# A change to a kernel

A Trainium2 kernel in raw Bass. Each change is traced through the code before it is run; then its result is given, and at the end why.

## The inputs

From the reference program:

~~~python
D_MODEL = 1024
BATCH = 1
SEQ = 512
DEPTH = 1
N_MIXERS = 2
N_ATTN_LAYERS = (DEPTH + N_MIXERS - 1) // N_MIXERS
N_FOURIER_LAYERS = DEPTH // N_MIXERS
N_DIFF_HEADS = 8
DIFF_HEAD_DIM = D_MODEL // N_DIFF_HEADS // 2
DIFF_V_DIM = 2 * DIFF_HEAD_DIM
Q_BLOCK = 128
N_FOURIER_GROUPS = 4
FOURIER_GROUP_DIM = D_MODEL // N_FOURIER_GROUPS
N_EXPERT_GROUPS = 4
EXPERTS_PER_GROUP = 4
N_EXPERTS = N_EXPERT_GROUPS * EXPERTS_PER_GROUP
EXPERT_TOP_K = 2
D_EXPERT = D_MODEL // 2
N_ADA = 6
ADA_INIT_SCALE = 0.5
EPS = 1e-6
DEPTH_2 = 2
N_ATTN_HEADS = 8
HEAD_DIM = D_MODEL // 16
ATTN_DIM = N_ATTN_HEADS * HEAD_DIM
FORGET_BIAS_MEAN = 3.0
POOL_WINDOWS = (2, 4, 8, 16)
N_POOL_GROUPS = len(POOL_WINDOWS)
POOL_GROUP_DIM = D_MODEL // 8
POOL_DIM = N_POOL_GROUPS * POOL_GROUP_DIM
EVEN_IN_DIM = 3 * ATTN_DIM + N_ATTN_HEADS + POOL_DIM
EVEN_MIX_DIM = ATTN_DIM + POOL_DIM
CONV_DIM = D_MODEL
CONV_WIDTH = 31
D_FF = 2816
FFN_CONV_WIDTH = 3
N_EVEN = (DEPTH_2 + 1) // 2
def setup_inputs(seed=0):
    out = dict(first_inputs(seed))
    for name, value in second_inputs(seed + 1).items():
        if name != "x":
            out[name + "_2"] = value
    return out
def setup_inputs(seed=0):
    import zlib
    import numpy as np
    out = dict(_drawn_inputs(seed))
    spreads = {}
    factors = {'norm_mix': 5.969,
     'norm_ffn': 4.306,
     'attn_lam_q1': 200.0,
     'attn_lam_k1': 53.16,
     'attn_lam_q2': 8.0,
     'attn_lam_k2': 8.0,
     'attn_subln': 6.316,
     'router_group_b': 8.0,
     'router_expert_b': 8.0,
     'even_q_norm_g_2': 6.118,
     'even_k_norm_g_2': 4.964,
     'odd_dw_b_2': 3.254,
     'odd_ln_b_2': 6.627,
     'ffn_conv_b_2': 3.172}
    for name, (base, spread) in spreads.items():
        noise = np.random.default_rng([zlib.crc32(name.encode()), seed]).standard_normal(out[name].shape)
        drawn = base * np.exp(spread * noise) if base else spread * noise
        out[name] = __import__('jax').numpy.asarray(drawn.astype(out[name].dtype))
    for name, factor in factors.items():
        out[name] = (out[name] * factor).astype(out[name].dtype)
    return out
~~~

## The kernel

This version passes the check below. Parts that the changes do not touch are left out, as marked.

~~~python
from contextlib import ExitStack
import concourse.bass as bass
from concourse import mybir
F32 = mybir.dt.float32
F32R = mybir.dt.float32r
I32 = mybir.dt.int32
U32 = mybir.dt.uint32
ALU = mybir.AluOpType
ACT = mybir.ActivationFunctionType
AX = mybir.AxisListType
P = 128
T = 512
NT = T // P
D = 1024
KC = D // P
H = 8
# ... lines 17 to 19 left out
FE = 512
FEC = FE // P
FF = 2816
FC = FF // P
WIN = (2, 4, 8, 16)
TAPS = 31
SLOTS = 4
AHEAD = 2
RING = 12
PARTS_M = 6
# ... lines 30 to 41 left out
LAST_FIRST = [KC - 1, KC - 2] + list(range(KC - 2))
# ... lines 43 to 82 left out
class Stream:
    def __init__(self, sem, name, src, raw, hi, lo, loaded=None, before=0):
        self.src, self.raw, self.hi, self.lo = src, raw, hi, lo
        self.loaded = [sem(f"{name}_loaded{s}") for s in range(SLOTS)] if loaded is None else loaded
        self.before = before
        self.hi_done = sem(f"{name}_hi_done")
        self.lo_done = sem(f"{name}_lo_done")
        self.used = sem(f"{name}_used")
    def load(self, sp, i, c, src_i=None):
        s = c % SLOTS
        j = i if src_i is None else src_i
        src = self.src[j:j + 1, s] if isinstance(j, int) else self.src[bass.ds(j, 1), s]
        sp.wait_ge(self.lo_done, i * SLOTS + (c + 1))
        sp.dma_start(self.raw[:, s, :], src).then_inc(self.loaded[s], 16)
    def split_hi(self, act, i, c):
        s = c % SLOTS
        act.wait_ge(self.loaded[s], i * 16 + (self.before + 16 * (c // SLOTS + 1)))
        act.wait_ge(self.used, i * SLOTS + (c + 1))
        act.activation(self.hi[:, s, :], self.raw[:, s, :], ACT.Copy).then_inc(self.hi_done, 1)
    def split_lo(self, dve, i, c):
        s = c % SLOTS
        dve.wait_ge(self.hi_done, i * SLOTS + (c + 1))
        dve.tensor_tensor(self.lo[:, s, :], self.raw[:, s, :], self.hi[:, s, :].bitcast(F32),
                          ALU.subtract).then_inc(self.lo_done, 1)
    def ready(self, pe, i, c):
        pe.wait_ge(self.lo_done, i * SLOTS + (SLOTS + c + 1))
    def multiplied(self, eng, i, c):
        eng.wait_ge(self.used, i * SLOTS + (SLOTS + c + 1))
    def parts(self, c, k, n=P):
        s = c % SLOTS
        return self.hi[:, s, k * n:(k + 1) * n], self.lo[:, s, k * n:(k + 1) * n]
class ExpertStream:
    def __init__(self, sem, src, ring, hi, lo, loaded):
        self.src, self.ring, self.hi, self.lo = src, ring, hi, lo
# ... lines 117 to 119 left out
        self.used = sem("m_used")
    def load(self, sp, base, i, c):
        sp.wait_ge(self.lo_done, base + (c + 1))
        src = self.src[i:i + 1, c] if isinstance(i, int) else self.src[bass.ds(i, 1), c]
        sp.dma_start(self.ring[:, c], src).then_inc(self.loaded[c][0], 16)
    def split_hi(self, act, base, lap, c):
        loaded, before = self.loaded[c % RING]
        act.wait_ge(loaded, lap * 16 + (before + 16 * (c // RING + 1)))
        act.wait_ge(self.used, base + (c + 1))
        act.activation(self.hi[c % PARTS_M], self.ring[:, c % RING], ACT.Copy).then_inc(self.hi_done, 1)
    def split_lo(self, dve, base, c):
        dve.wait_ge(self.hi_done, base + (c + 1))
        dve.tensor_tensor(self.lo[c % PARTS_M], self.ring[:, c % RING], self.hi[c % PARTS_M].bitcast(F32),
                          ALU.subtract).then_inc(self.lo_done, 1)
    def ready(self, pe, base, c):
        pe.wait_ge(self.lo_done, base + (RING + c + 1))
    def multiplied(self, eng, base, c):
        eng.wait_ge(self.used, base + (PARTS_M + c + 1))
    def parts(self, c, k, n):
        return self.hi[c % PARTS_M][:, k * n:(k + 1) * n], self.lo[c % PARTS_M][:, k * n:(k + 1) * n]
def build(nc, a, out):
    ctx = ExitStack()
    with ctx:
# ... lines 143 to 149 left out
        with ExitStack() as st:
            h_hi = sb("h_hi", [P, KC, T], F32R, stack=st)
            h_lo = sb("h_lo", [P, KC, T], F32R, stack=st)
# ... lines 153 to 156 left out
        with ExitStack() as st:
            tmp = sb("tmp", [P, 4, T], stack=st)
# ... lines 159 to 169 left out
        gain_e = sb("gain_e", [P, KC])
# ... lines 171 to 173 left out
        std, rstd = junk[:, 0], junk[:, 1]
# ... lines 175 to 192 left out
        o_ssq, o_std, o_r = o_roots[:, 0], o_roots[:, 1], o_roots[:, 2]
# ... lines 194 to 206 left out
        with ExitStack() as st:
            a_hi = sb("a_hi", [P, KC, T], F32R, stack=st)
            a_lo = sb("a_lo", [P, KC, T], F32R, stack=st)
            v2 = sb("v2", [P, NT, T], stack=st)
# ... lines 211 to 215 left out
            wf_hi = sb("wf_hi", [P, KC, H], F32R, stack=st)
            wf_lo = sb("wf_lo", [P, KC, H], F32R, stack=st)
            nck = sb("nck", [P, 4, T], stack=st)
            qk2 = sb("qk2", [P, 2, 2, T], stack=st)
            sq2 = sb("sq2", [P, 2, T], stack=st)
            negc = sb("negc", [P, T], stack=st)
            r_kept = const[:, CONST["before"].start:CONST["before"].start + T]
            sel = const[:, CONST["before"].start:CONST["dist"].stop].rearrange("p (h c) -> p h c", h=H)
            pt2 = sb("pt2", [P, 2, NT, P], stack=st)
# ... lines 225 to 230 stand in the diff
        with ExitStack() as st:
            with ExitStack() as st2:
                act_out = sb("act_out", [P, KC, T], stack=st2)
            blocks = act_out[:].rearrange("p k (n c) -> p (k n) c", c=32)
            c_lo = sb("c_lo", [P, KC, T], F32R, stack=st)
# ... lines 236 to 244 left out
        with ExitStack() as st:
# ... lines 246 to 252 left out
            rms_t = e_x0[:, 0:4 * P].rearrange("p (n c) -> p n c", n=4)
            gain_sq = e_x0[:, 4 * P:4 * P + 32 * KC].rearrange("p (k c) -> p k c", k=KC)
# ... lines 255 to 270 left out
            gates = sb("gates", [P, 2, NT], stack=st)
# ... lines 272 to 295 left out
        ps = ctx.enter_context(nc.psum_tensor("ps", [P, 8, T], F32))
        SSQ, RB, FIRST = 7, 6, 4
# ... lines 298 to 313 left out
        R_AT = 2 * P
# ... lines 315 to 320 left out
        def C(name, i=0, w=None):
            s = CONST[name]
            return const[:, s] if w is None else const[:, s.start + i:s.start + i + w]
        def PR(name, i=0, w=None):
            s = PARAM[name]
            return param[:, s] if w is None else param[:, s.start + i:s.start + i + w]
# ... lines 327 to 336 left out
        sb_ = Stream(sem, "b", a["w_b"], raw, w_hi, w_lo, in_late, 16 * KC)
        fetched = [sem(f"fetched{s}") for s in range(2)]
        sm = ExpertStream(sem, a["w_m"], ring, [w_hi[:, s] for s in range(SLOTS)] + [m_hi[:, s] for s in range(PARTS_M - SLOTS)],
# ... lines 340 to 345 left out
        x_new, sq_done, sq_free = sems("x_new sq_done sq_free")
        std_done, rstd_done, rms_step, rb_done = sems("std_done rstd_done rms_step rb_done")
# ... lines 348 to 353 left out
        o_std_done, o_r_done, o_scaled, o_tr = sems("o_std_done o_r_done o_scaled o_tr")
        h_turned, h_tok_done, shift_done, h_stored, router_mm = sems("h_turned h_tok_done shift_done h_stored router_mm")
        wr_step, bias_mm, gain_diag_done, shift_in, std_split = sems("wr_step bias_mm gain_diag_done shift_in std_split")
        route, route_sel, route_exp, rounds_done = sems("route route_sel route_exp rounds_done")
# ... lines 358 to 364 left out
        y_evicted, scattered, y_free, y_added, y_turned = sems("y_evicted scattered y_free y_added y_turned")
        y_loaded = in_ada
        late_step, late_hi_done, late_lo_done = lam_step, std_split, route_sel
        out_sem = sem("out_sem")
        w2_in, b_sq, b_ms, b_ln, b_rt, qk_new = sems("w2_in b_sq b_ms b_ln b_rt qk_new")
# ... lines 370 to 375 stand in the diff
        c_stored, c_spread = in_c, y_loaded
        win_step, mix_step, mixed_done, pool_mm = sems("win_step mix_step mixed_done pool_mm")
        g_ck, g_nck, g_s, g_free, g_nm, g_exp, g_r, g_p = sems(
            "g_ck g_nck g_s g_free g_nm g_exp g_r g_p")
        g_tr, g_pt, g_o, g_hi, g_lo = sems("g_tr g_pt g_o g_hi g_lo")
# ... lines 381 to 389 left out
        def shifted_rows(p, g, first, sets):
            n = SHIFTS * (sets - 1) + T
            rows = glu[32 * g:32 * (g + 1), p, first:first + n]
# ... lines 393 to 395 left out
        def _(sp):
# ... lines 397 to 475 left out
            sp.wait_ge(x_new, 5 * KC)
            sp.dma_start(taps_w[:], a["taps_w"]).then_inc(taps_in, 16)
            def shift_rows_of(q, p, first, sets, groups=GROUPS):
                sp.wait_ge(glu_done, q + 3)
                for g in range(groups):
                    sp.dma_start(*shifted_rows(p, g, first, sets)).then_inc(shifted_in[p], 16)
# ... lines 482 to 496 left out
            for n, m in enumerate(LAST_FIRST):
                sp.wait_ge(x_new, 6 * KC + n + 1)
# ... lines 499 to 501 left out
        def _(act):
            norm = [0]
            def rms_square(n, j, k, ready=None, src=x, sem=x_new):
                if j == 0:
                    sqrt_table()
                if ready is not None:
                    act.wait_ge(sem, ready + j + 1)
# ... lines 509 to 518 stand in the diff
                for j, k in enumerate(order):
                    rms_square(n, j, k, ready, src, sem)
            def gained_hi(k, f, ready):
                act.wait_ge(x_new, ready + k + 1)
                act.activation(h_hi[:, k], x[:, k], ACT.Copy, scale=PR("ffn_norm", f * KC + k, 1)).then_inc(hhi_done, 1)
            def split_and_square(stream, i, c0, blocks, n, ready, done=0, behind=None, gain=None):
                for c in range(KC + 1):
                    if done <= c < blocks:
                        stream.split_hi(act, i, c0 + c + AHEAD)
                    if c:
                        if gain is not None:
                            gained_hi(c - 1, gain, ready)
                        rms_square(n, c - 1, c - 1, ready)
                    if behind is not None and c in behind:
                        behind[c]()
            def rms_std(n):
                act.wait_ge(sq_free, 4 + KC * (n + 1))
                act.activation(std, ps[:, sum_bank(n), 0:P], ACT.Sqrt, bias=C("eps"), scale=1.0 / D).then_inc(std_done, 1)
            def hi_parts(at, bias=None, after={}):
                for k in range(KC):
                    act.wait_ge(t_done, at + k + 1)
                    if bias is None:
                        ins = act.activation(h_hi[:, k], tmp[:, k % 4], ACT.Copy)
                    else:
                        ins = act.activation(h_hi[:, k], tmp[:, k % 4], ACT.Identity, bias=bias(k))
                    ins.then_inc(hhi_done, 1)
                    if k in after:
                        sb_.split_hi(act, 0, after[k])
# ... lines 547 to 552 left out
            for k in range(KC):
                if k == KC // 2:
                    act.wait_ge(in_x1, 16)
                act.wait_ge(sq_free, k + 1)
                act.activation(tmp[:, k % 4], x[:, k], ACT.Square).then_inc(sq_done, 1)
# ... lines 558 to 560 left out
            for k in range(KC):
                act.wait_ge(t_done, k + 1)
                act.activation(h_hi[:, k], tmp[:, k % 4], ACT.Identity, bias=mod[:, k:k + 1]).then_inc(hhi_done, 1)
                sa.split_hi(act, 0, k + 1)
            def stage_bias(h):
                if h >= 2:
                    act.wait_ge(s_free, NT * (h - 1))
                act.activation(hd_bias[:, h % 2], C("dist"), ACT.Copy, scale=C("slope", h, 1)).then_inc(hd_ready, 1)
# ... lines 569 to 671 left out
            for t in range(NT):
                act.wait_ge(h_turned, t + 1)
                act.activation(h_tok[:, t].rearrange("p (b c) -> p b c", b=2), ps[:, turned_at(t):turned_at(t) + 2], ACT.Copy,
                               scale=r_tok[:, t:t + 1]).then_inc(h_tok_done, 1)
# ... lines 676 to 691 left out
            def evict_y(base, c, n, s, bank=5):
                sm.multiplied(act, base, c)
                act.wait_ge(y_free, n + 1)
                act.activation(e_y[s][:].rearrange("p (b c) -> p b c", b=2), ps[:, bank:bank + 2], ACT.Copy).then_inc(y_evicted, 1)
            def expert_act(r, e, s):
# ... lines 697 to 711 left out
                if last:
                    act.wait_ge(y_evicted, n + 1)
                    act.activation(late_hi[0], e_y[0][:], ACT.Copy).then_inc(late_hi_done, 1)
            with act.Fori(0, n_rounds) as r:
                base, lap = r * (12 * NE), r * NE
                act.wait_ge(late_hi_done, r + NT)
                for c in range(AHEAD_M):
                    sm.split_hi(act, base, lap, c)
                    if c == 1:
                        act.wait_ge(first_turned, r + 2)
                        act.activation(e0_hi[:, 0:KC // 2].rearrange("p k c -> p (k c)"), ps[:, FIRST], ACT.Copy).then_inc(first_hi, 1)
                act.wait_ge(e_turned, r * NE + 3)
                act.activation(e0_hi[:, KC // 2:].rearrange("p k c -> p (k c)"), ps[:, FIRST + 1], ACT.Copy).then_inc(e_hi_done, 1)
                for c in range(8):
                    sm.split_hi(act, base, lap, c + AHEAD_M)
# ... lines 727 to 735 left out
            act.activation(late_hi[1], e_y[1][:], ACT.Copy).then_inc(late_hi_done, 1)
            sqrt_table()
            sb_.split_hi(act, 0, 0)
            squares_of_both(KC)
            act.wait_ge(rms_step, 2)
            act.activation(std, rms_t[:, 0], ACT.Sqrt, bias=C("eps2"), scale=1.0 / D).then_inc(std_done, 1)
            act.activation(rms_t[:, 1], ps[:, SSQ, 0:P], ACT.Sqrt, bias=C("eps"), scale=1.0 / D).then_inc(std_done, 1)
# ... lines 743 to 757 stand in the diff
                sb_.multiplied(act, 0, (K2 if key else Q2) + 3 * i)
                if i:
                    act.wait_ge(qk_new, 2 * i + key - 1)
                act.activation(sq2[:, key], ps[:, bank], ACT.Square).then_inc(b_sq, 1)
            def ln_qk(i, key):
                act.wait_ge(b_ms, 2 * i + key + 1)
                bank = SSQ if i else 2 + key
                act.activation(sq2[:, key], ps[:, bank], ACT.Ln, bias=C("eps")).then_inc(b_ln, 1)
            def exp_qk(i, key):
                act.wait_ge(b_ln, 2 * i + key + 1)
                act.activation(sq2[:, key], sq2[:, key], ACT.Exp, scale=-0.5).then_inc(b_rt, 1)
            def evict_u(i):
                sb_.multiplied(act, 0, U2 + 3 * i)
                act.activation(u2[:, i, 16:], ps[:, 1], ACT.Copy).then_inc(u2_done, 1)
            def pooled_hi(g):
                act.wait_ge(pool_mm, g + 1)
                act.activation(a_hi[:, NG + g], ps[:, SSQ], ACT.Copy, scale=PR("pool_scale", g, 1)).then_inc(hhi_done, 1)
            def first_neg_c():
                act.wait_ge(g_ck, 1)
                act.activation(nck[:, 0], ps[:, 0], ACT.Copy).then_inc(g_nck, 1)
            def g_exps(g):
                n = (head_step(g)[2] + 1) * P
                act.wait_ge(g_nm, g + 1)
                act.activation(tmp[:, g % 4, 0:n], tmp[:, g % 4, 0:n], ACT.Exp, bias=at_nm[:, g % 2, 0:1],
# ... lines 782 to 789 left out
            def g_out_hi(both):
                i, q = both // NT, both % NT
                act.wait_ge(g_o, both + 1)
                act.activation(a_hi[:, i, q * P:(q + 1) * P], ps[:, RB, 0:P], ACT.Copy).then_inc(g_hi, 1)
            act.wait_ge(f_step, 2)
            act.activation(fl[:, 2], fl[:, 1], ACT.Exp, scale=-1.0).then_inc(f_exp, 1)
# ... lines 796 to 845 left out
            def ffn_act(f, n, t_at, i0, c0):
                rms_std(n)
                sb_.split_hi(act, i0, c0 + AHEAD)
                def up(it, first):
                    for c in range(SLOTS):
# ... lines 851 to 855 left out
                        act.activation(tmp[:, c], ps[:, c], ACT.Identity,
                                       scale=PR_at("ffn_w", it, 6, 3 * p + (f * 2 + val) * 3 * FC + 2),
# ... lines 858 to 879 left out
            def conv_act(it, first, last=False):
                for c in range(SLOTS):
                    if first and c == 1:
                        sb_.split_hi(act, 22, 2 + c + AHEAD)
                    if c % 2:
# ... lines 885 to 894 left out
                        act.activation(part[:, p], glu[:, p, 0:T], ACT.Identity, bias=PR_at("dw_b", it, 2, p),
                                       scale=PR_at("dw_w", it, 2 * TAPS, p * TAPS)).then_inc(prod_done, 1)
                        for j in range(1, POOL_TAPS):
# ... lines 898 to 901 left out
                            act.activation(prod[:, n % 4], glu[:, p, j:j + T], ACT.Copy,
                                           scale=PR_at("dw_w", it, 2 * TAPS, p * TAPS + j)).then_inc(prod_done, 1)
# ... lines 904 to 930 left out
        def _(pe):
            def rms_sum(n, k, src=None):
                pe.wait_ge(sq_done, KC * n + k + 1)
                sum_of(tmp[:, k % 4] if src is None else src[:, k], 0, k == 0, k == KC - 1, bank=sum_bank(n))
            def sum_of(sq, at, first, end, by=None, bank=SSQ, free=True):
                for t in range(NT):
                    last = pe.matmul(ps[32 * t:32 * (t + 1), bank, at:at + P], ones[:, 0:32] if by is None else by, sq[:, t * P:(t + 1) * P],
                                     start=first, stop=end, skip_group_check=True, tile_position=(0, 32 * t))
                if free:
                    last.then_inc(sq_free, 1)
            def rms_three(n, j):
                if j == SUMMED - 1:
                    pe.wait_ge(sq_free, 4 + KC * n + SUMMED)
                    sum_of(squares_of(n), 0, True, False, bank=sum_bank(n), free=False)
                elif j >= SUMMED:
                    pe.wait_ge(sq_done, KC * n + j + 1)
                    sum_of(tmp[:, j % 4], 0, False, j == KC - 1, bank=sum_bank(n))
            def spread(rows, bank, done=rb_done):
                for t in range(NT):
                    last = pe.matmul(ps[:, bank, t * P:(t + 1) * P], C("pick", t * P, P), rows, start=True, stop=True,
                                     skip_group_check=True)
                last.then_inc(done, 1)
            def unread(n, bank=2):
                for _ in range(n):
                    pe.matmul(ps[:, bank], C("ident"), const[:, 0:T], start=True, stop=True, skip_group_check=True)
            def rms_sums(n, src=None, first=0):
                for k in range(first, KC):
                    if k == KC - 1:
                        unread(1)
                    rms_sum(n, k, src)
                unread(2)
                pe.wait_ge(rstd_done, n + 1)
                spread(rstd, RB)
                unread(4)
            def parts_made(k, at):
                pe.wait_ge(hlo_done, at + k + 1)
            def product(dst, w, k, first, last, src_hi=None, src_lo=None):
                hi, lo = w
                a_hi = h_hi[:, k] if src_hi is None else src_hi
                a_lo = h_lo[:, k] if src_lo is None else src_lo
                pe.matmul(dst, hi, a_hi, start=first, stop=False, skip_group_check=True)
                pe.matmul(dst, hi, a_lo, start=False, stop=False, skip_group_check=True)
                return pe.matmul(dst, lo, a_hi, start=False, stop=last, skip_group_check=True)
            def two_products(i, c, banks, at=None, stream=sb_, between=None, src=None):
                stream.ready(pe, i, c + 1)
                for k in range(KC):
                    if between is not None:
                        between(k)
                    if at is not None and at(k) is not None:
                        parts_made(k, at(k))
                    for n in range(2):
                        last = product(ps[:, banks + n], stream.parts(c + n, k), k, k == 0, k == KC - 1,
# ... lines 983 to 994 stand in the diff
            for k in range(KC):
                rms_sum(0, k)
            pe.wait_ge(rstd_done, 1)
            spread(rstd, RB)
            for k in range(KC):
                sa.ready(pe, 0, k)
                parts_made(k, 0)
                if k == 0:
                    pe.wait_ge(rb_copied, 1)
                for b in range(2 * NT):
                    last = product_t(ps[:, b], sa.parts(k, b // NT, T), k, b % NT, k == 0, k == KC - 1)
                    if k == KC - 1 and b < 2 * NT - 1:
                        last.then_inc(v_mm, 1)
                last.then_inc(sa.used, 1)
            def qk_part(c, bank, half):
                if half == 0:
                    sa.ready(pe, 0, c)
                    if c > KC + 2:
                        pe.wait_ge(acc_free, c - KC)
                for k in range(KC // 2 * half, KC // 2 * (half + 1)):
                    last = product(ps[:, bank], sa.parts(c, k), k, k == 0, k == KC - 1)
                if half:
                    last.then_inc(sa.used, 1)
# ... lines 1018 to 1080 left out
            pe.matmul(ps[:, RB, LAM_AT:LAM_AT + 2], ones[0:DH, :], lam_prod[0:DH, :], start=True, stop=True,
                      skip_group_check=True).then_inc(lam_mm, 1)
# ... lines 1083 to 1179 left out
            def slots_of(made):
                pe.wait_ge(onehot_done, made)
                for b in range(2 * NT):
                    last = pe.matmul(ps[:, SSQ, 0:NE * FIELDS], onehot[:, b // NT, b % NT],
                                     tok_table[:, b].rearrange("p e f -> p (e f)"), start=(b == 0), stop=(b == 2 * NT - 1),
                                     skip_group_check=True)
# ... lines 1186 to 1207 left out
            def expert_in(base, c0, bank, second_half=None, src=None, between=None):
                x_hi, x_lo = src or (e_hi, e_lo)
                for b in range(4):
# ... lines 1211 to 1215 left out
                    for j in range(2):
                        hi, lo = sm.parts(c0 + b, j, FE)
# ... lines 1218 to 1228 left out
            def expert_down(base, c0, n, bank=5, src=None, turned_in=None):
# ... lines 1230 to 1233 left out
                for f in range(FEC):
# ... lines 1235 to 1237 left out
                    for half in range(2):
                        hi, lo = sm.parts(c0 + f, half, T)
                        dst = ps[:, bank + half]
# ... lines 1241 to 1243 left out
                    last.then_inc(sm.used, 1)
# ... lines 1245 to 1255 left out
            pe.sem_inc(sm.used, PARTS_M)
# ... lines 1257 to 1276 left out
            pe.wait_ge(sm.used, n_rounds * (12 * NE) + PARTS_M)
            pe.sem_inc(sb_.used, SLOTS)
            pe.wait_ge(y_evicted, n_rounds * NE + 1)
            pe.wait_ge(y_added, NT)
            for k in LAST_FIRST:
                for t in range(NT):
# ... lines 1283 to 1315 stand in the diff
                    last = product(ps[:, bank], sb_.parts(c, k), k, k == 0, k == KC - 1)
                if k1 == KC:
                    last.then_inc(sb_.used, 1)
# ... lines 1319 to 1324 stand in the diff
                        pe.wait_ge(qk_new, 2 * i - 1)
                in_part(Q2 + 3 * i, 3 if i else SSQ, k0, k1)
            def k_part(i, k0, k1):
                if k0 == 0:
                    sb_.ready(pe, 0, K2 + 3 * i)
                    if i:
                        pe.wait_ge(qk_new, 2 * i)
                    else:
                        pe.wait_ge(x_new, 3 * KC)
                in_part(K2 + 3 * i, 5, k0, k1)
            def u_part(i, k0, k1):
                if k0 == 0:
                    sb_.ready(pe, 0, U2 + 3 * i)
                    if i:
                        pe.wait_ge(u2_done, i)
                    else:
                        pe.wait_ge(v2_done, NT)
                in_part(U2 + 3 * i, 1, k0, k1)
            def mean_square(i, key):
# ... lines 1344 to 1350 left out
                bank = SSQ if i else 2 + key
                pe.matmul(ps[:, bank], C("pair"), sq2[:, key], start=True, stop=True, skip_group_check=True).then_inc(b_ms, 1)
# ... lines 1353 to 1358 left out
            def running_sum():
                pe.wait_ge(f_step, 4)
                first = True
                for t in range(NT):
                    for j in range(t + 1):
                        last = pe.matmul(ps[:, RB, (NT + t) * H:(NT + t + 1) * H], C("upto") if j == t else ones[:],
                                         fl[:, 4, j * H:(j + 1) * H], start=first, stop=(j == t), skip_group_check=True)
                        first = False
# ... lines 1367 to 1384 left out
            def g_scores(both):
# ... lines 1386 to 1396 left out
                for j in range(2):
                    pe.matmul(ps[:, 2 * j, q * P:(q + 1) * P], C("ident"), C("causal"), start=False, stop=True,
                              skip_group_check=True).then_inc(g_s, 1)
# ... lines 1400 to 1545 left out
            def taps(it, p, last=False):
# ... lines 1547 to 1552 left out
                for n in range(sets):
                    for g in range(GROUPS):
                        done = pe.matmul(ps[32 * g:32 * (g + 1), 4 + p], blocks[:, at + (g * sets + n)],
                                         shifted[:, p, g, SHIFTS * n:SHIFTS * n + T], start=(n == 0), stop=(n == sets - 1),
                                         skip_group_check=True, tile_position=(0, 32 * g))
# ... lines 1558 to 1597 left out
        def _(dve):
# ... lines 1599 to 1601 left out
            def normalise(h_at, gain, bias=None, after={}):
                def chunk(k):
                    dve.scalar_tensor_tensor(out=tmp[:, k % 4], in0=x[:, k], scalar=gain(k), in1=ps[:, RB],
                                             op0=ALU.mult, op1=ALU.mult).then_inc(t_done, 1)
                def lo(k):
                    dve.wait_ge(hhi_done, h_at + k + 1)
                    if bias is None:
                        ins = dve.tensor_tensor(h_lo[:, k], tmp[:, k % 4], h_hi[:, k].bitcast(F32), ALU.subtract)
                    else:
                        ins = dve.scalar_tensor_tensor(out=h_lo[:, k], in0=tmp[:, k % 4], scalar=bias(k),
                                                       in1=h_hi[:, k].bitcast(F32), op0=ALU.add, op1=ALU.subtract)
                    ins.then_inc(hlo_done, 1)
                chunk(0)
                chunk(1)
                for k in range(KC):
                    lo(k)
                    if k + 2 < KC:
                        chunk(k + 2)
                    if k in after:
                        sb_.split_lo(dve, 0, after[k])
# ... lines 1622 to 1817 left out
                link(dve.tensor_copy(numbers[:, n // 2, n % 2], C("tok")))
            link(dve.tensor_scalar(numbers[:, 1, 1], C("tok"), float(T), None, ALU.add))
            for j in range(LATE):
                link(dve.tensor_scalar(dst_late[:, j:j + 1], C("tok")[:, 0:1], FAR, float(2 * T + j), ALU.mult, ALU.add))
# ... lines 1822 to 1927 left out
            def hidden_lo(n, hi=hid_hi[:], lo=hid_lo[:]):
                dve.wait_ge(hid_hi_done, n + 1)
                dve.tensor_tensor(lo.rearrange("p f c -> p (f c)"), ps[:, 4], hi.bitcast(F32).rearrange("p f c -> p (f c)"),
                                  ALU.subtract).then_inc(hid_lo_done, 1)
# ... lines 1932 to 1938 left out
            def expert_dve(r, e):
# ... lines 1940 to 1942 left out
                for c in range(8, 20):
                    if not last or c + AHEAD_M < 24:
                        sm.split_lo(dve, base, c + AHEAD_M)
# ... lines 1946 to 1959 left out
                slots_wanted()
            dve.sem_inc(hid_done, 1)
            dve.sem_inc(hid_lo_done, 1)
            dve.sem_inc(e_lo_done, 1)
            dve.wait_ge(rounds_done, 1)
# ... lines 1965 to 1970 stand in the diff
                dve.wait_ge(slot_idx, r * 3 + 1)
                dve.scalar_tensor_tensor(out=slot_rows_f[:], in0=over(slot_table[:, :, 2], 1, [P, 2, NE]), scalar=-4096.0,
                                         in1=slot_table[:, :, 0:2].rearrange("p e f -> p f e"), op0=ALU.mult, op1=ALU.add)\
                   .then_inc(slot_idx, 1)
# ... lines 1975 to 1981 stand in the diff
                sm.split_lo(dve, base, 1)
                sm.split_lo(dve, base, 2)
                dve.wait_ge(e_hi_done, r * NE + 1)
                dve.tensor_tensor(e0_lo[:, KC // 2:].rearrange("p k c -> p (k c)"), ps[:, FIRST + 1],
                                  e0_hi[:, KC // 2:].bitcast(F32).rearrange("p k c -> p (k c)"), ALU.subtract).then_inc(e_lo_done, 1)
                sm.split_lo(dve, base, 3)
                for c in range(4, 8 + AHEAD_M):
                    sm.split_lo(dve, base, c)
# ... lines 1990 to 1995 left out
            dve.wait_ge(sm.lo_done, n_rounds * (12 * NE) + RING)
# ... lines 1997 to 2005 left out
            for j in range(LATE):
                dve.tensor_tensor(onehot[:, j], over(token_at[:, j], 2, [P, NT, P]), over(C("iota"), 1, [P, NT, P]),
                                  ALU.is_equal).then_inc(late_lo_done, 1)
            for j in range(LATE):
                dve.wait_ge(late_hi_done, n_rounds + (NT + j))
# ... lines 2011 to 2022 stand in the diff
            dve.tensor_tensor(rms_t[:, 0], ps[:, SSQ, P:2 * P], rms_t[:, 3], ALU.add).then_inc(rms_step, 1)
            dve.wait_ge(std_done, 3)
# ... lines 2025 to 2034 stand in the diff
            for k in range(KC):
                dve.scalar_tensor_tensor(out=x[:, k], in0=x[:, k], scalar=PR("norm_final", k, 1), in1=ps[:, RB - 1],
                                         op0=ALU.mult, op1=ALU.mult).then_inc(x_new, 1)
                if k == KC // 2:
                    sb_.split_lo(dve, 0, Q2 + 1)
# ... lines 2040 to 2044 left out
            dve.tensor_tensor(fl[:, 0].rearrange("p (t h) -> p t h", t=NT),
                              ps[:, RB, 0:NT * H].rearrange("p (t h) -> p t h", t=NT),
                              over(PR("b_f"), 1, [P, NT, H]), ALU.add).then_inc(mix_step, 1)
# ... lines 2048 to 2053 left out
            dve.scalar_tensor_tensor(out=fl[:, 4], in0=fl[:, 0], scalar=0.0, in1=fl[:, 3], op0=ALU.min,
                                     op1=ALU.subtract).then_inc(f_step, 1)
            dve.wait_ge(f_mm, V_MM + 3)
            dve.tensor_copy(cq[:].rearrange("p t h -> p (t h)"), ps[:, RB, NT * H:2 * NT * H]).then_inc(f_step, 1)
            sb_.split_lo(dve, 0, Q2 + 4)
            dve.wait_ge(f_mm, V_MM + 4)
            dve.tensor_scalar(negc[0:H], ps[0:H, RB], -1.0, None, ALU.mult).then_inc(negc_done, 1)
# ... lines 2061 to 2067 left out
            def mix(g):
                w = win[:, g]
                dve.wait_ge(win_step, (g + 1) * (g + 2) // 2)
                dve.tensor_tensor(fix16[:, g % 2], w[:, 16:32], C("invcount", 16 * g, 16), ALU.mult).then_inc(mix_step, 1)
                dve.scalar_tensor_tensor(out=w[:, 32:], in0=w[:, 32:], scalar=1.0 / WIN[g],
                                         in1=u2[:, g, 32:], op0=ALU.mult, op1=ALU.subtract).then_inc(mix_step, 1)
                dve.wait_ge(mix_step, 2 * g + 3)
                dve.tensor_tensor(w[:, 16:32], fix16[:, g % 2], u2[:, g, 16:32], ALU.subtract).then_inc(mixed_done, 1)
# ... lines 2076 to 2216 left out
            def taps_dve(it, p):
# ... lines 2218 to 2221 left out
                for n in range(DVE_TAPS):
# ... lines 2223 to 2229 left out
                    src = part[:, p:p + 1] if on and on not in before else acc
# ... lines 2231 to 2249 left out
            def last_taps():
# ... lines 2251 to 2253 left out
                for n in range(LAST_TAPS):
                    j = TAPS - LAST_TAPS + n
                    src, w, acc = glu[:, p, j:j + T], PR("dw_w", q * TAPS + j, 1), fresh[n % 2]
# ... lines 2257 to 2331 left out
        def _(pool):
# ... lines 2333 to 2411 left out
            def window(g, d):
                n, w = g * (g + 1) // 2 + d, 2 ** d
                src = u2[:, g] if d == 0 else win[:, g] if (g - d) % 2 else win_tmp[:]
# ... lines 2415 to 2567 left out
~~~

## The check

Each version is built for the chip and then run in the instruction-level simulator with its race detector on. The run must end, and the outputs must be finite and agree with the reference within bounds. A version can fail by a data race, a semaphore race, a deadlock, NaN or inf, wrong values, a read of memory that it has not written, or a refusal by the build. The simulator fills memory that was never written with NaN and refuses most reads of bytes that still belong to an earlier tile. The race detector takes semaphore waits and drains, with what follows from them, as order. Queue order serves between TensorE's matmuls and transposes, except in the row-tile case below; on another engine it does not order a compute instruction's write after an earlier compute instruction's read, whatever the distance. It also counts as data races, when nothing orders them, two engines on one PSUM bank and 32-partition quadrant, reads included; two matmuls from different row tiles of one tiling mode into one bank and quadrant; and two Pool instructions in which different Q7 cores both read or both write the same 16 partitions, the cores being counted from each operand's start partition. A wait on an engine's compute instruction covers its earlier compute instructions. Most reads of SBUF or PSUM bytes last written under another tensor's name are refused, padding included.

## Change 1, to the kernel above

~~~diff
--- before.py
+++ after.py
@@ -225,6 +225,7 @@
             fl = sb("fl", [P, 5, NT * H], stack=st)
             cq, fix16 = o_std, o_r.rearrange("p t h -> p (t h)").rearrange("p (n c) -> p n c", n=2)
             gain_q = o_ssq[:, 0, 0:1]
+            r2_tok = o_ssq[:, 1, 0:NT]
         with ExitStack() as st:
             gv_hi = sb("gv_hi", [P, FC, T], F32R, stack=st)
             gv_lo = sb("gv_lo", [P, FC, T], F32R, stack=st)
@@ -370,6 +371,7 @@
         v2_done, zeroed, u2_done = sems("v2_done zeroed u2_done")
         wf_hi_done, f_mm, f_copied = lam_e, v_mm, cond_done
         wf_done = sem("wf_done")
+        plain_hi, plain_lo, r2_mm = o_scaled, o_tr, route_exp
         f_step, f_exp = sems("f_step f_exp")
         negc_done, glu_zero = ones_done, rb_copied
         sel_done = sem("sel_done")
@@ -509,10 +511,23 @@
                 act.wait_ge(sq_free, KC * n + j + 1)
                 act.activation(tmp[:, j % 4], src[:, k], ACT.Square).then_inc(sq_done, 1)
             def squares_of_both(ready):
-                for j, k in enumerate(LAST_FIRST):
-                    act.wait_ge(x_new, ready + j + 1)
-                    act.wait_ge(sq_free, KC * 2 + max(4, 2 * j - 2))
-                    act.activation(tmp[:, j % 4], x[:, k], ACT.Square).then_inc(sq_done, 1)
+                def plain(k):
+                    act.wait_ge(x_new, ready + k + 1)
+                    act.activation(a_hi[:, k], x[:, k], ACT.Copy, scale=gain_e[:, k:k + 1]).then_inc(plain_hi, 1)
+                def square(k):
+                    act.wait_ge(sq_free, KC * 2 + max(4, 2 * k - 2))
+                    act.activation(tmp[:, k % 4], x[:, k], ACT.Square).then_inc(sq_done, 1)
+                for k in range(KC // 2):
+                    plain(k)
+                    square(k)
+                for k in range(KC // 2, KC):
+                    plain(k)
+                act.wait_ge(y_turned, KC)
+                sb_.split_hi(act, 0, 1)
+                for k in range(KC // 2, KC):
+                    square(k)
+                sb_.split_hi(act, 0, 2)
+                sb_.split_hi(act, 0, 3)
             def sqrt_table():
                 act.activation(scrap[:, 0:1], ones[:, 0:1], ACT.Sqrt)
             def rms_squares(n, ready=None, src=x, order=range(KC), sem=x_new):
@@ -743,15 +758,15 @@
             act.sem_inc(sq_done, KC)
             act.wait_ge(w2_in, 32)
             act.activation(wf_hi[:], w_f[:], ACT.Copy).then_inc(wf_hi_done, 1)
-            sb_.split_hi(act, 0, 1)
-            hi_parts(2 * KC, after={2: 2, 5: 3})
+            hi_parts(2 * KC)
             for c in range(Q2, Q2 + 3):
                 sb_.split_hi(act, 0, c)
+            act.wait_ge(rms_step, 3)
+            sb_.multiplied(act, 0, SLOTS - 1)
+            for t in range(NT):
+                act.activation(v2[:, t], ps[:, t], ACT.Copy, scale=r2_tok[:, t:t + 1]).then_inc(v2_done, 1)
             act.wait_ge(f_mm, V_MM + 1)
             act.activation(negc[0:H], ps[0:H, 4], ACT.Copy).then_inc(f_copied, 1)
-            sb_.multiplied(act, 0, SLOTS - 1)
-            for t in range(NT):
-                act.activation(v2[:, t], ps[:, t], ACT.Copy).then_inc(v2_done, 1)
             sb_.split_hi(act, 0, Q2 + 3)
             def square_qk(i, key):
                 bank = 5 if key else 3 if i else SSQ
@@ -983,12 +998,13 @@
                                        *(() if src is None else (src[0][:, k], src[1][:, k])))
                         if k == KC - 1:
                             last.then_inc(stream.used, 1)
-            def product_t(dst, w, k, t, first, last):
+            def product_t(dst, w, k, t, first, last, src=None):
                 hi, lo = w
+                x_hi, x_lo = src or (h_hi, h_lo)
                 tok = slice(t * P, (t + 1) * P)
-                pe.matmul(dst, h_hi[:, k, tok], hi, start=first, stop=False, skip_group_check=True)
-                pe.matmul(dst, h_lo[:, k, tok], hi, start=False, stop=False, skip_group_check=True)
-                return pe.matmul(dst, h_hi[:, k, tok], lo, start=False, stop=last, skip_group_check=True)
+                pe.matmul(dst, x_hi[:, k, tok], hi, start=first, stop=False, skip_group_check=True)
+                pe.matmul(dst, x_lo[:, k, tok], hi, start=False, stop=False, skip_group_check=True)
+                return pe.matmul(dst, x_hi[:, k, tok], lo, start=False, stop=last, skip_group_check=True)
             pe.sem_inc(sa.used, SLOTS)
             pe.sem_inc(sq_free, 4)
             pe.wait_ge(ones_done, 1)
@@ -1283,33 +1299,43 @@
                     pe.matmul(ps[:, k, t * P:(t + 1) * P], y_tok[:, 0, t, k * P:(k + 1) * P], C("ident"), start=(t == 0),
                               stop=False, is_transpose=True, skip_group_check=True)
             pe.wait_ge(late_lo_done, 3 + 2 * LATE)
-            for k in LAST_FIRST:
+            for k in range(KC):
                 for j in range(LATE):
                     for part in (late_hi, late_lo):
                         last = pe.matmul(ps[:, k], part[j][:, k * P:(k + 1) * P], onehot[:, j].rearrange("p t c -> p (t c)"),
                                          start=False, stop=(j == LATE - 1 and part is late_lo), skip_group_check=True)
                 last.then_inc(y_turned, 1)
-            pe.wait_ge(x_new, KC + 2)
-            for j, k in enumerate(LAST_FIRST):
-                pe.wait_ge(sq_done, 2 * KC + j + 1)
-                sum_of(tmp[:, j % 4], 0, j == 0, j == KC - 1)
-                sum_of(tmp[:, j % 4], P, False, j == KC - 1, gain_sq[:, k])
-            unread(2)
-            pe.wait_ge(rstd_done, 3)
-            spread(rstd, RB)
-            unread(2)
-            pe.wait_ge(wf_done, 1)
+            def sums_of_both(first):
+                for k in range(first, first + KC // 2):
+                    pe.wait_ge(sq_done, 2 * KC + k + 1)
+                    sum_of(tmp[:, k % 4], 0, k == 0, k == KC - 1)
+                    sum_of(tmp[:, k % 4], P, False, k == KC - 1, gain_sq[:, k])
             for c in range(SLOTS):
                 sb_.ready(pe, 0, c)
                 for k in (2 * c, 2 * c + 1):
-                    parts_made(k, 2 * KC)
+                    pe.wait_ge(plain_lo, H + k + 1)
                     for t in range(NT):
-                        last = product_t(ps[:, t], sb_.parts(c, k % 2, T), k, t, k == 0, k == KC - 1)
-                    gates = product(ps[0:H, 4], (wf_hi[:, k], wf_lo[:, k]), k, k == 0, k == KC - 1)
-                last.then_inc(sb_.used, 1)
-                if c == 0:
-                    pe.wait_ge(rstd_done, 4)
-                    spread(rms_t[:, 2], RB - 1)
+                        if k == 0:
+                            pe.wait_ge(x_new, KC + t + 1)
+                        last = product_t(ps[:, t], sb_.parts(c, k % 2, T), k, t, k == 0, k == KC - 1, (a_hi, a_lo))
+                    if k % 2:
+                        last.then_inc(sb_.used, 1)
+                    if k < 2:
+                        pe.wait_ge(x_new, 2 * KC)
+                        sums_of_both(k * (KC // 2))
+                    if k == 2:
+                        pe.wait_ge(std_done, 4)
+                        pe.matmul(ps[:, SSQ, R_AT:R_AT + NT], std, C("pick").rearrange("p (t c) -> p t c", t=NT)[:, :, 0], start=True,
+                                  stop=True, skip_group_check=True).then_inc(r2_mm, 1)
+                    if k == 3:
+                        pe.wait_ge(rstd_done, 3)
+                        spread(rstd, RB)
+                        pe.wait_ge(rstd_done, 4)
+                        spread(rms_t[:, 2], RB - 1)
+            pe.wait_ge(wf_done, 1)
+            for k in range(KC):
+                parts_made(k, 2 * KC)
+                gates = product(ps[0:H, 4], (wf_hi[:, k], wf_lo[:, k]), k, k == 0, k == KC - 1)
             gates.then_inc(f_mm, 1)
             def in_part(c, bank, k0, k1):
                 for k in range(k0, k1):
@@ -1319,6 +1345,8 @@
             def q_part(i, k0, k1):
                 if k0 == 0:
                     sb_.ready(pe, 0, Q2 + 3 * i)
+                    if i == 0:
+                        pe.wait_ge(rms_step, 3)
                     if i == 1:
                         pe.wait_ge(b_ln, 2)
                     elif i:
@@ -1965,6 +1993,7 @@
             n_rounds = dve.value_load(rounds[0:1, 0:1], min_val=1, max_val=NT)
             with dve.Fori(0, n_rounds) as r:
                 base = r * (12 * NE)
+                sm.split_lo(dve, base, 0)
                 dve.wait_ge(slots_done, r + 1)
                 dve.wait_ge(idx_ready, r * COPIES + 1)
                 dve.tensor_copy(slot_table[:].rearrange("p e f -> p (e f)"), ps[:, SSQ, 0:NE * FIELDS]).then_inc(slot_idx, 1)
@@ -1975,7 +2004,6 @@
                 dve.wait_ge(slot_idx, r * 3 + 2)
                 dve.tensor_scalar(slot_rows[:], slot_rows_f[:], 4096.0, None, ALU.add).then_inc(slot_idx, 1)
                 dve.tensor_tensor(slot_gate[:], slot_table[:, :, 3], slot_table[:, :, 4], ALU.add)
-                sm.split_lo(dve, base, 0)
                 dve.wait_ge(first_hi, r + 2)
                 dve.tensor_tensor(e0_lo[:, 0:KC // 2].rearrange("p k c -> p (k c)"), ps[:, FIRST],
                                   e0_hi[:, 0:KC // 2].bitcast(F32).rearrange("p k c -> p (k c)"), ALU.subtract).then_inc(first_lo, 1)
@@ -2011,12 +2039,28 @@
                 dve.tensor_tensor(late_lo[j], e_y[j][:], late_hi[j].bitcast(F32), ALU.subtract).then_inc(late_lo_done, 1)
             gain = over(PR("norm_final"), 2, [P, KC, 32])
             dve.tensor_tensor(gain_sq, gain, gain, ALU.mult)
-            for n, k in enumerate(LAST_FIRST):
-                dve.wait_ge(y_turned, n + 1)
+            dve.tensor_tensor(gain_e[:], PR("norm_final"), PR("even_norm"), ALU.mult)
+            sb_.split_lo(dve, 0, 0)
+            def updated(k):
+                dve.wait_ge(y_turned, k + 1)
                 dve.scalar_tensor_tensor(out=x[:, k], in0=ps[:, k], scalar=mod[:, 5 * KC + k:5 * KC + k + 1],
                                          in1=x[:, k], op0=ALU.mult, op1=ALU.add).then_inc(x_new, 1)
-            sb_.split_lo(dve, 0, 0)
-            dve.tensor_tensor(gain_e[:], PR("norm_final"), PR("even_norm"), ALU.mult)
+            def plain(k):
+                dve.wait_ge(plain_hi, H + k + 1)
+                dve.scalar_tensor_tensor(out=a_lo[:, k], in0=x[:, k], scalar=gain_e[:, k:k + 1], in1=a_hi[:, k].bitcast(F32),
+                                         op0=ALU.mult, op1=ALU.subtract).then_inc(plain_lo, 1)
+            for n in range(2):
+                updated(2 * n)
+                updated(2 * n + 1)
+                plain(n)
+            for k in range(4, KC):
+                updated(k)
+            for k in range(2, 5):
+                plain(k)
+            sb_.split_lo(dve, 0, 1)
+            for k in range(5, KC):
+                plain(k)
+            sb_.split_lo(dve, 0, 2)
             dve.wait_ge(sq_free, 4 + KC * 4)
             dve.tensor_scalar(rms_t[:, 3], ps[:, SSQ, 0:P], C("eps"), None, ALU.mult).then_inc(rms_step, 1)
             dve.wait_ge(rms_step, 1)
@@ -2025,10 +2069,13 @@
             dve.reciprocal(rstd, std).then_inc(rstd_done, 1)
             dve.wait_ge(std_done, 4)
             dve.reciprocal(rms_t[:, 2], rms_t[:, 1]).then_inc(rstd_done, 1)
+            dve.wait_ge(r2_mm, 2 + 1)
+            dve.reciprocal(r2_tok, ps[:, SSQ, R_AT:R_AT + NT]).then_inc(rms_step, 1)
+            sb_.split_lo(dve, 0, 3)
             dve.wait_ge(wf_hi_done, 1 + 1)
             dve.tensor_tensor(wf_lo[:], w_f[:], wf_hi[:].bitcast(F32), ALU.subtract).then_inc(wf_done, 1)
             dve.wait_ge(rb_done, 3)
-            normalise(2 * KC, lambda k: gain_e[:, k:k + 1], after={2: 1, 5: 2, 7: 3})
+            normalise(2 * KC, lambda k: gain_e[:, k:k + 1])
             sb_.split_lo(dve, 0, Q2)
             dve.tensor_scalar(gain_q[:], PR("q_norm"), DH ** -0.5, None, ALU.mult).then_inc(f_step, 1)
             dve.wait_ge(rb_done, 4)
~~~

### Trace

**1. Inventory, in the diff's order.**
- Names: `r2_tok = o_ssq[:, 1, 0:NT]`; `plain_hi`, `plain_lo`, `r2_mm` alias `o_scaled`, `o_tr`, `route_exp`.
- ACT `squares_of_both`: writes `a_hi[:, k]` from raw x, squares in order 0..7, takes `split_hi` 1, 2, 3.
- ACT later: `hi_parts` without `after`; `v2` copies scaled by `r2_tok`, now before the `negc` copy.
- PE `product_t` gains `src`.
- PE late loop in order 0..7; V product on `a_hi`/`a_lo` in banks 0-3; sums, token matmul and spreads placed between chunks; gates in their own loop; `q_part(0)` waits `rms_step` 3.
- DVE expert round: `sm.split_lo(dve, base, 0)` moves to the top.
- DVE: `gain_e` and `split_lo` 0 come earlier; `updated`/`plain`; `split_lo` 1, 2, 3 move; new reciprocal into `r2_tok`; `normalise` without `after`.

**2. `r2_tok` bytes.** `fix16` reshapes `o_r` from "p t h" to 2 x 16, so each root holds NT x H = 32 values. `o_ssq[:, 1, 0:4]` is elements 8..11 and `gain_q` is element 0: disjoint. `fix16` and `cq` use `o_r` and `o_std`. The new reciprocal writes `r2_tok`, under the same tensor.

**3. Aliased semaphores.** The waits assume bases 8 (`H + k + 1`) on `o_scaled` and `o_tr`, and 2 on `route_exp` (`2 + 1`). The earlier increments are in left-out lines. Eight heads fit the base 8, but the printed lines cannot confirm any of the three.

**4. First trips.** PE issues all `y_tok` transposes, then late matmuls for k=0, giving `y_turned` 1. DVE `updated(0)` gives `x_new` 9, `updated(1)` 10, then `plain(0)` waits `plain_hi` 9. ACT `plain(0)` waits `x_new >= 8+0+1` and supplies it. ACT `square(0)` waits `sq_free >= 16+4`, the total left by two finished norms plus the initial 4. No cycle: `plain(1)` needs `x_new` 10, already issued ahead of DVE's wait.

**5. Can V products hit a bank DVE still reads?** Bank t is read by `updated(t)`, and `if k == 0: pe.wait_ge(x_new, KC + t + 1)` covers exactly that: 9, 10, 11, 12. Meanwhile DVE reads banks 4-7. Sums into bank 7 wait `x_new` 2*KC = 16, which also frees 4, 5 and 6 for gates and spreads. Closed.

**6. Middle trip, squares against sums.** After k=0, PE sums chunks 0..3, needing `sq_done` 17..20, which ACT gives without PE. Those add 8 to `sq_free`: 20 to 28. ACT `square(4)` needs 16+6=22, `square(7)` needs 16+12=28. ACT first does `split_hi(1)`, needing `used >= 2`, with 4 seeded. PE k=1 uses chunk 0's second half, then sums 4..7, reaching `sq_free` 36 = `4 + KC*4`. DVE's wait is met.

**7. Chunk c=1 and the token matmul.** `ready(1)` needs `lo_done` 6. DVE reaches `split_lo(1)` after `plain(4)`, with ACT's `split_hi(1)` already free of PE except `y_turned` 8. k=2 then waits `std_done` 4. ACT needs `rms_step` 2, which DVE gives after `sq_free` 36. DVE passed `plain` 5..7 and `split_lo(2)` first; ACT did those highs first and `split_hi` 2 and 3 before the square roots. PE issues the matmul (r2_mm 3); DVE, after both reciprocals, takes it, raises `rms_step` to 3, then `split_lo(3)`. PE needs that only at k=6. k=3 waits `rstd_done` 3 and 4, which precede DVE's `r2_mm` wait. No cycle.

**8. Bank 7 during the token matmul.** DVE read it before `rms_step` 2, ACT before `std_done` 4; PE waits 4. Its `start=True` clears written-bits over bank 7, but the sums are complete and their data consumed. DVE's read at columns 256..259 is followed by `q_part(0)` only after `rms_step` 3. Closed.

**9. Values.** Partitions 32t..32t+31 of `std` hold token block t. With `std` stationary, out[c,t] = sum over p of std[p,c]*pick[p,t,0], the same selection `spread` makes, so token tP+c sits at partition c, column t. The product's output rows are tokens within t, so `scale=r2_tok[:, t:t+1]` matches. `std` is sqrt(G/D + eps*S/D + eps^2), the combined norm over `norm_final` and `even_norm`; `a_hi + a_lo` is x*gain_e. Same algebra as normalising first. ACT pointer scales and a DVE reciprocal with one PSUM input are legal.

**10. Ordering of `gain_e` and x.** DVE writes `gain_e` before `updated(0)`; ACT waits `x_new` 9, and DVE's `plain(0)` waits on ACT. The Trainium skill warns that same-engine read-after-write on VectorE is not safe by itself; here `plain_hi` carries the order for both x[:, k] and `gain_e`. x is rescaled in place only after `rb_done` 4, which PE gives after all plain parts exist.

**11. `used` and the gates.** Increments land at k=1,3,5,7: 5, 6, 7, 8. ACT's `multiplied(0, 3)` needs 8 and precedes the `v2` copies. Old `used` 8 followed most of the gates too; now it does not. The `negc` copy waits `f_mm`, which is incremented on the last gates matmul. `hi_parts` reaches ACT after `rb_done` 3 from k=3, so `normalise` can run while PE finishes V. `u_part(0)` still waits `v2_done`, and bank 5 still waits 3*KC.

**12. Expert round.** `split_lo` 0 needs `hi_done base+1`. ACT performs `split_hi` 0 as its first split of the round, before `first_turned`, so it needs nothing from the slot code now behind it. `used >= base+1` leaves five chunks of slack of the seeded six. `lo_done` keeps its order. Whether Pool holds the last evictions of round r-1 for round r's slots is in left-out lines.

**13. Does `split_lo(0)` overwrite late parts?** It used to follow all updates. The matching `split_hi(0)` already ran right after the `late_hi[1]` copy without any `y_turned` wait, so slot 0 of `w_hi` is no late part. The definition of `late_lo` is left out. Slots 1..3 are written after `updated(7)` on DVE and after `y_turned` 8 on ACT.

**14. Bytes of `a_hi`/`a_lo`, now written early.** They share stacked space with other phases. `y_tok` is safe: `y_turned` 1 comes after all transposes, and a wait covers earlier TensorE work. `onehot`, still read by late matmuls, and `e_x0`, holding `rms_t` and `gain_sq`, would suffer if they lay there; their offsets are left out. Previously `wf_hi`, from the same group as `a_hi`, was also written while `rms_t` lived, so that group is at least partly clear of it. Nothing printed shows an overlap.

**15. Removed waits.** `x_new KC+2` is replaced by 9..12 and 16. `parts_made` remains for the gates. The `unread` matmuls only filled time.

**16. Weighing.** No cycle, bank conflict or wrong value follows from the printed lines. The riskiest new access is the early write of `a_hi[:, 0]`. Against `y_tok` it is closed by `act.wait_ge(x_new, ready + k + 1)` through `y_turned`; against `onehot` and `e_x0` only the left-out layout decides. The forecast is a pass, with an overlay race as the main remaining danger.

Verdict before the run: it passes the check (chance of passing: 73 in 100).

### Result

The version passed the check. It also gave the right result on a Trainium2 chip.

## Why change 1 passed

A near version failed with a data race:

~~~text
PsumBankConflict: PSUM bank conflict (core 0): PE WRITE(ps) and the earlier Activation READ(ps) both use PSUM bank 7, partitions 0-31, and nothing orders them: the earlier instruction is Activation instruction #535 and engine PE is only synchronized with Activation instructions through #534.
Prior Instruction I-1664 : ACT Activation out=[dt.float32@e_x0_set+128:[[1024, 128], [1, 128]]] in=[dt.float32@ps_set+3584:[[4096, 128], [1, 128]], dt.float32@const_set:[[2259, 128], [1, 1]], 0.0009765625, 0] func=ActivationFunctionType.Sqrt  update:S[std_done]++1
[cut]
~~~

From that version to this one:

~~~diff
--- before.py
+++ after.py
@@ -1325,5 +1325,5 @@
                         sums_of_both(k * (KC // 2))
                     if k == 2:
-                        pe.wait_ge(std_done, 3)
+                        pe.wait_ge(std_done, 4)
                         pe.matmul(ps[:, SSQ, R_AT:R_AT + NT], std, C("pick").rearrange("p (t c) -> p t c", t=NT)[:, :, 0], start=True,
                                   stop=True, skip_group_check=True).then_inc(r2_mm, 1)
~~~

The tightest spot is PSUM bank 7. The new token matmul writes `ps[:, SSQ, R_AT:R_AT + NT]`, columns 256 to 259, with `std` as its stationary operand. ACT's first Sqrt writes `std`, raising `std_done` to 3. Its second, `act.activation(rms_t[:, 1], ps[:, SSQ, 0:P], ACT.Sqrt, ...)`, still reads columns 0 to 127 of that bank and raises it to 4. `pe.wait_ge(std_done, 4)` covers both; DVE's earlier reads of the bank come before `rms_step` 2, for which the first Sqrt waits.

The near version waits for 3. That makes `std` ready but leaves the second Sqrt free to run beside the matmul. The message names this read: source `ps_set+3584` is 7 x 512, bank 7, destination `e_x0_set+128` is `rms_t[:, 1]`, and PE is synchronized only through #534 while the reader is #535. It names the PE side only as a write to bank 7; the changed wait makes the token matmul the likely one.

The rule is the check's, one bank and one 32-partition quadrant. The Trainium skill's page on PSUM states the same: disjoint columns still collide, with error 1004 and mostly wrong data for the reader. The near version was not run on a chip.

The trace in hindsight. The forecast was right. Step 8 decided it: "ACT before `std_done` 4; PE waits 4" is the line whose weaker form failed. Recounted: `sq_free` goes 20, 28, 36; `square(4)` and `square(7)` need 22 and 28; `used` reaches 8; `x_new` 9 to 12 guards banks 0 to 3. Steps 3, 12, 13 and 14 rested on left-out lines: alias bases, Pool's side of the expert round, and the places of the late parts, `onehot` and `e_x0`. Step 9 took the contents of `pick` and `eps2` from their use. The pass, in the simulator and on the chip, shows no fault from any of these, though it does not print the bases or offsets. Step 16 ranked the `a_hi` write riskiest; the near miss lay in step 8.

To carry over. When a new matmul is put into a PSUM bank that another engine reads in several instructions, check that its wait covers the last of those reads, not just the one that produces the matmul's operand, even if the columns are disjoint.
